# A change to a kernel

A Trainium2 kernel in raw Bass. Each change is traced through the code before it is run; then its result is given, and at the end why.

## The inputs

From the reference program:

~~~python
D_MODEL = 1024
BATCH = 1
SEQ = 512
DEPTH = 2
HEAD_DIM = 64
MLA_HEADS = 6
MLA_NOPE = 64
MLA_ROPE = 32
MLA_V = 64
MLA_Q_LORA = 256
MLA_KV_LORA = 128
NSA_HEADS = 6
NSA_KV_HEADS = 2
NSA_GROUP = NSA_HEADS // NSA_KV_HEADS
NSA_BRANCHES = 3
CMP_LEN = 32
CMP_STRIDE = 16
CMP_HIDDEN = 128
SEL_LEN = 64
SEL_TOPK = 16
WINDOW = 512
SB_HEADS = 4
D_MIX = MLA_HEADS * MLA_V + NSA_HEADS * HEAD_DIM + SB_HEADS * HEAD_DIM
D_FF = 2816
ROPE_THETA = 500000.0
PARTIAL_ROT = HEAD_DIM // 4
Q_BLOCK = 128
EPS = 1e-6
NEG_INF = -1e30
FORCE_SCORE = 1e4
NSA_KV_W = NSA_KV_HEADS * HEAD_DIM
IN_WIDTHS = (MLA_Q_LORA, MLA_KV_LORA, MLA_ROPE,
             NSA_HEADS * HEAD_DIM,
             NSA_KV_W, NSA_KV_W, NSA_KV_W, NSA_KV_W, NSA_KV_W, NSA_KV_W,
             NSA_HEADS * NSA_BRANCHES,
             SB_HEADS * HEAD_DIM, SB_HEADS * HEAD_DIM, SB_HEADS * HEAD_DIM)
D_IN = sum(IN_WIDTHS)
DEPTH_2 = 1
CHUNK = 128
GM_GROUPS = 8
GM_GROUP_DIM = 64
WINDOW_2 = 128
Q_HEADS = 8
def setup_inputs(seed=0):
    out = dict(first_inputs(seed))
    for name, value in second_inputs(seed + 1).items():
        if name != "x":
            out[name + "_2"] = value
    return out
def setup_inputs(seed=0):
    import zlib
    import numpy as np
    out = dict(_drawn_inputs(seed))
    spreads = {}
    factors = {'mla_q_norm': 5.514,
     'mla_kv_norm': 4.479,
     'nsa_gate_bias': 4.326,
     'nsa_cmp_pos_k': 8.0,
     'ffn2_norm': 2.926,
     'attn_norm_g_2': 3.288,
     'gm_v_norm_g_2': 6.896,
     'gm_b_spatial_2': 6.128,
     'attn_sinks_2': 61.112,
     'ffn_norm_g_2': 2.679,
     'router_group_b_2': 3.308,
     'router_expert_b_2': 32.913}
    for name, (base, spread) in spreads.items():
        noise = np.random.default_rng([zlib.crc32(name.encode()), seed]).standard_normal(out[name].shape)
        drawn = base * np.exp(spread * noise) if base else spread * noise
        out[name] = __import__('jax').numpy.asarray(drawn.astype(out[name].dtype))
    for name, factor in factors.items():
        out[name] = (out[name] * factor).astype(out[name].dtype)
    return out
~~~

## The kernel

This version passes the check below. Parts that the changes do not touch are left out, as marked.

~~~python
from contextlib import ExitStack
import numpy as np
import concourse.bass as bass
from concourse import mybir
ALU = mybir.AluOpType
ACT = mybir.ActivationFunctionType
AX = mybir.AxisListType
F32 = mybir.dt.float32
F32R = mybir.dt.float32r
P = 128
S = 512
D = 1024
KC = D // P
TB = S // P
# ... lines 15 to 18 left out
FS = 256
GC = 0.7978845608028654
HD = 64
C_CQ, C_CKV, C_KR, C_NQ, C_KC, C_VC, C_KS, C_VS, C_KW, C_VW, C_G, C_SQ, C_SK, C_SV, C_END = (
    int(v) for v in np.cumsum([0, 256, 128, 32, 384, 128, 128, 128, 128, 128, 128, 18, 256, 256, 256]))
_CONST = {}
# ... lines 25 to 87 left out
MIX = (
# ... lines 89 to 96 left out
    + [("uq", 0, 12, "act"), ("kn", 0, 13, "act"), ("uq", 1, 12, "act"), ("rope", 0, None, "dve")]
    + [j for h in range(1, 5) for j in (("kn", h, 13, "act"), ("uq", h + 1, 12, "act"), ("rope", h, None, "dve"))]
    + [("kn", 5, 13, "act"), ("mv", 0, 13, "act"), ("rope", 5, None, "dve"), ("mv", 1, 13, "act")]
# ... lines 100 to 106 stand in the diff
           ("sb", 3), ("p", 7)] + [("q", c) for c in range(KC)]
OUT_T = {j: T_LIN + len(HEADS) + i for i, j in enumerate(OUT_SEQ)}
T_MIX = T_LIN + len(HEADS) + len(OUT_SEQ)
# ... lines 110 to 113 left out
NHD = len(HEADS)
TLF = TL - NHD
N_SPLIT = 10
LAST_TICKET = {}
# ... lines 118 to 124 stand in the diff
GELU_IN_AT = {("rope", 9): 1, ("rope", 0): 0}
GELU_AT = {("sv", 1): 1, ("uq", 2): 0}
GELU_OUT_AT = {("rope", 12): 1, ("rope", 2): 0}
LAST_TICKET[10] = TICKET["xs_k", 0]
LAST_TICKET[11] = TICKET["rope", 12]
P_LOAD, Q_LOAD = (14, 15, 16, 18), 17
# ... lines 131 to 135 left out
SLOT_DMAS = [2 * NSL + sum(MIX_DMAS[s::3]) for s in range(3)]
SB_PLACE = {0: (0, 0), 1: (1, P), 2: (2, 0), 3: (1, 0)}
UNITS = []
for _kind, _h in HEADS:
    for _i in range(TB):
        br = ["mla"] if _kind == "mla" else ["cmp", "sel", "win"]
        for _b in br:
# ... lines 143 to 149 stand in the diff
def run_slices(eng, n, up_step, down_step):
    up_step(0, 0)
    with eng.Fori(0, (n - 1) // 2) as i:
# ... lines 153 to 157 left out
def build(nc, a, out):
    with ExitStack() as ctx:
        def sb(name, shape):
            return ctx.enter_context(nc.sbuf_tensor(name, shape, F32))
        def sem(name):
            return ctx.enter_context(nc.semaphore(name))
        const = sb("const", [P, _CN])
        def cst(name, rows=P, lo=0, hi=None):
            c0, c1 = _CONST[name]
            return const[0:rows, c0 + lo:(c1 if hi is None else c0 + hi)]
        ident = cst("ident")
# ... lines 169 to 186 left out
        place_of["probs"] = nc.sbuf_base
        probs = sb("probs", [P, 3, S])
        probs_T = sb("probs_T", [P, 2, S])
# ... lines 190 to 192 left out
        cmp_w2 = sb("cmp_w2", [P, 2, HD])
        hid_cmp = sb("hid_cmp", [P, 2, 62])
        cmp_t = sb("cmp_t", [P, 4, 62])
        bias_c = sb("bias_c", [P, 2])
# ... lines 197 to 203 stand in the diff
        rel = sb("rel", [32, 8])
        bs = sb("bs", [8, P])
        rw = sb("rw", [P, KC, 20])
        rb = sb("rb", [P, 20])
        lg = sb("lg", [P, TB, 20])
        rx = sb("rx", [P, 14, TB, 16])
# ... lines 210 to 223 left out
        def view(*dims):
            n = int(np.prod(dims))
            v = arena[:, off[0]:off[0] + n]
            off[0] += n
            if len(dims) == 2:
                v = v.rearrange("p (a b) -> p a b", b=dims[1])
            return v
        q6 = view(6, S)
        k6 = view(6, S)
        mv = view(TB, 384)
        nq = view(3, S)
        nk = view(4, S)
        vsw = view(2 * TB, P)
        vs, vw = (vsw.rearrange("p (b t) d -> p b t d", t=2)[:, :, t, :] for t in range(2))
        sq_T = view(2, S)
        sk_T = view(2, S)
        sv = view(TB, 256)
        pairs, pos_at, cmp_in = [], [], []
        for _ in range(2):
            first = off[0]
            pairs.append(view(2, S))
            pos_at.append(view(16, 2)[:, :, 0])
            cmp_in.append(first)
        assert cmp_in[1] + 2 * S + 31 + 16 * 30 < 18000
# ... lines 248 to 254 stand in the diff
        sig_b = arena[:, 0:KC * S].rearrange("p (a b) -> p a b", b=S)
        bias_t = view(8, 256)
        gv = view(S)
        ab_at = off[0]
        ab_T = view(8, S)
# ... lines 260 to 262 left out
        ws_n = probs_T[:, :, :].rearrange("p a (b c) -> p (a b) c", c=P)
        rrow = rx[0:8, :, :, :].rearrange("p a b c -> p (a b c)")[:, 0:384]
        gelu_t = [probs[:, c, :] for c in range(2)]
# ... lines 266 to 326 left out
        acc = [ctx.enter_context(nc.psum_tensor(f"acc{i}", [P, S], F32)) for i in range(2)]
        score = [ctx.enter_context(nc.psum_tensor(f"score{i}", [P, S], F32)) for i in range(4)]
        turn = [ctx.enter_context(nc.psum_tensor(f"turn{i}", [P, S], F32)) for i in range(2)]
# ... lines 330 to 344 left out
        w_loaded = [sem(f"w_loaded{s}") for s in range(3)]
        small_loaded = sem("small_loaded")
        acc_full = sem("acc_full")
# ... lines 348 to 386 left out
        pt_ready = sem("pt_ready")
# ... lines 388 to 407 left out
        rel_stored = sem("rel_stored")
        bias_loaded = sem("bias_loaded")
# ... lines 410 to 415 stand in the diff
        ab_split = sem("ab_split")
        merged_hi_ready = sem("merged_hi_ready")
# ... lines 418 to 474 left out
        def dmajor(name, p=P):
            return a[name].rearrange("l (c p) f -> l p c f", p=p)
        w_gate = [dmajor("ffn1_w_gate"), dmajor("ffn2_w_gate")]
        w_up = [dmajor("ffn1_w_up"), dmajor("ffn2_w_up")]
        w_down = [dmajor("ffn1_w_down"), dmajor("ffn2_w_down")]
        w_in, w_out = dmajor("w_in"), dmajor("w_out")
        w_uq, w_ukv = dmajor("mla_w_uq"), dmajor("mla_w_ukv")
        x_tok = a["x"].rearrange("a (b p) d -> p (a b) d", p=P)
# ... lines 483 to 489 stand in the diff
        X_ROWS = {"g": 4, "u": 4, "d": 2}
        def s3(s, c, n):
            return slot[s][:, 0:c * n].rearrange("p (c n) -> p c n", n=n)
        SECOND = ([("u", 0), ("u", 256), ("q", 0), ("v", 0), ("v", 256), ("q", 256), ("kv", 0)]
# ... lines 494 to 500 stand in the diff
                 + [("q", c, 2) for c in range(2)] + [("v", b, 3 + b // 2) for b in range(4)]
                 + [("q", c, 5) for c in range(2, 4)] + [("k", 0, 6), ("vtok", 0, 6)]
# ... lines 503 to 505 left out
                 + [("pa", c, 15 + c // 4) for c in range(8)]
                 + [("pb", c, 17 + c // 4) for c in range(8)]
# ... lines 508 to 511 left out
        T2 = {(n, i): j for j, (n, i, _) in enumerate(SEC_T)}
        LAST2 = {ld: j for j, (_, _, ld) in enumerate(SEC_T) if ld is not None}
# ... lines 514 to 516 left out
        def _(sp):
# ... lines 518 to 554 left out
            def ffn(l, ph):
                def load(s, sl, ap):
# ... lines 557 to 560 left out
                    sp.dma_start(s3(s, KC, FS) if s < 2 else s3(2, 2, D), ap).then_inc(w_loaded[s], 16)
# ... lines 562 to 569 left out
            def mix_loads(l):
                wi = w_in[l]
                def cols(s, c0, n, at_=0, w=256):
                    sp.dma_start(s3(s, KC, w)[:, :, at_:at_ + n], wi[:, :, c0:c0 + n]).then_inc(w_loaded[s], 16)
                for n in range(NLM):
# ... lines 575 to 616 left out
                    elif n == 12:
                        sp.dma_start(s3(s, 2, 576), w_uq[l]).then_inc(w_loaded[s], 16)
                    elif n == 13:
                        sp.dma_start(s3(s, 1, 768), w_ukv[l]).then_inc(w_loaded[s], 16)
                    elif n < 12:
                        w1 = a["nsa_cmp_w1_k" if n == 11 else "nsa_cmp_w1_v"][l].rearrange("(c q d) j -> q d c j", q=2, d=HD)
                        for q in range(2):
# ... lines 624 to 630 stand in the diff
                ffn(l, 0)
                mix_loads(l)
                ffn(l, 1)
# ... lines 634 to 636 left out
            for n, (name, c0) in enumerate(SECOND):
# ... lines 638 to 645 left out
                if name == "q":
                    for c in range(2):
                        for g in range(2):
# ... lines 649 to 657 stand in the diff
                    first = {"u": 0, "v": 512, "kv": 1536, "gate": 1792}[name]
                    sp.dma_start(s3(s, KC, 256), w_in2[:, :, first + c0:first + c0 + 256]
                                 ).then_inc(w_loaded[s], 16)
            sp.wait_ge(acc_full, full_at(L, 0, T2["wo", KC - 1] + 1))
# ... lines 662 to 705 left out
        L = DEPTH
        OUT_HEADS = [("mla", h) for h in range(6)] + [("nsa", h) for h in range(6)]
        ROPES = ([(q6[0:96, h, :], "mla", ("uq", h)) for h in range(6)]
# ... lines 709 to 723 left out
        for i in range(6):
            EVAC["uq", i] = (q6[0:96, i, :], 96.0 ** -0.5)
            EVAC["kn", i] = (k6[0:HD, i, :], 1.0)
        for i in range(TB):
            EVAC["mv", i] = (mv[:, i, :], 1.0)
        def taken(eng, l, base, n):
            eng.wait_ge(acc_free[n % 2], free_at(l, base, n + 2))
        def unit_info(n):
            kind, h, i, br, first, last = UNITS[n]
            blk = slice(i * P, (i + 1) * P)
# ... lines 734 to 764 stand in the diff
        @block.tensor
        def _(pe):
            mm = nc.tensor.matmul
            def acc_wait(l, base, n):
                pe.wait_ge(acc_free[n % 2], free_at(l, base, n))
                return acc[n % 2]
            def slot_wait(s, l, n_dmas):
                pe.wait_ge(w_loaded[s], at(l, 16 * SLOT_DMAS[s], 16 * n_dmas))
            def window_bias():
                pe.wait_ge(const_loaded, 16)
                pe.wait_ge(params_loaded, N_PARAMS)
                mm(turn[1][0:8, 0:384], rel[:, :], cst("bucket_rows", rows=32), start=True, stop=True
                   ).then_inc(rel_full, 1)
            def sum_squares(k, sq, n_direct):
# ... lines 779 to 782 left out
                mm(turn[0][:, :], cst("ones"), sums, start=False, stop=True).then_inc(ssq_full, 1)
            def slices(l, ph):
                base, gub = (B1, B2)[ph], ph * 2 * NSL
                def half(sl, w):
# ... lines 787 to 792 left out
                    hi, lo = [t[:, :].rearrange("p (c n) -> p c n", n=FS) for t in (w_hi[w], w_lo[w])]
# ... lines 794 to 815 left out
                def down(sl, par, last):
# ... lines 817 to 819 left out
                    hi, lo = [t[:, :].rearrange("p (c n) -> p c n", n=D) for t in (w_hi[tile], w_lo[tile])]
# ... lines 821 to 856 left out
            def by_token(ps, s, width, col, n, blocks, n_k=KC, src=h_T):
                for j, b in enumerate(blocks):
                    for kc in range(n_k):
                        m = mm(ps[:, j * n:(j + 1) * n], src[:, kc, b * P:(b + 1) * P],
                               s3(s, n_k, width)[:, kc, col:col + n], start=kc == 0, stop=kc == n_k - 1)
                return m
            def attend(l, per, u0, n_units, info, s_done, fr, fbase, head0):
                def scores(n):
                    u = info(n)
                    if n >= 4:
                        pe.wait_ge(s_done, at(l, per, u0 + n - 3))
                    mm(score[n % 4][:, 0:u["w"]], u["q"], u["k"], start=True, stop=True).then_inc(s_full, 1)
                def turns(n):
                    u = info(n)
# ... lines 871 to 890 stand in the diff
                AHEAD = 3
                for n in range(min(AHEAD, n_units)):
# ... lines 893 to 900 left out
            def mix(l):
                def compress(kv, j0, j1):
                    name, ld = (("xs_k", 11), ("xs_v", 10))[kv]
                    if j0 == 0:
                        slot_wait(ld % 3, l, NSL + sum(MIX_DMAS[ld % 3:ld + 1:3]))
# ... lines 906 to 915 left out
                for n, (name, i, ld, who) in enumerate(MIX):
                    if ld is not None and ld < N_SPLIT:
                        pe.wait_ge(mix_w_split, at(l, N_SPLIT, ld + 1))
                    elif ld is not None:
                        s = ld % 3
                        slot_wait(s, l, NSL + sum(MIX_DMAS[s:ld + 1:3]))
# ... lines 922 to 929 left out
                    if (name, i) == ("kc", 0):
# ... lines 931 to 934 left out
                        mm(turn[1][:, :], cst("ones"), probs[:, 2, :], start=True, stop=True).then_inc(lssq_full, 1)
# ... lines 936 to 974 left out
                    elif name == "rope":
                        t, kind, _ = ROPES[i]
# ... lines 977 to 1026 left out
                def out_first(c):
# ... lines 1028 to 1033 left out
                    for kc in range(6):
                        cols = slice(kc * 256 + (c % 2) * P, kc * 256 + (c % 2) * P + P)
                        hi, lo = out_hi[j % 2][:, cols], out_lo[P_LOAD[j] % 3][:, cols]
# ... lines 1037 to 1065 left out
                slot_wait(ld % 3, l, NSL + sum(MIX_DMAS[ld % 3:ld + 1:3]))
# ... lines 1067 to 1109 left out
            def chunk_of(ps, ld, width, col, hi, lo, kcs, n_k, ready=None, sem_=h_split):
# ... lines 1111 to 1125 left out
            def linear2(n, name, i, ld, kcs=range(KC), ready=None):
                ps = acc_wait(L, 0, n) if kcs[0] == 0 else acc[n % 2]
                pe.wait_ge(sec_split, ld + 1)
                hi, lo = (h_hi, h_lo) if name == "u" else mix_h
# ... lines 1130 to 1145 left out
            def sliding_and_gates():
                u0 = L * NU
                def scores(n):
# ... lines 1149 to 1151 left out
                    mm(score[n % 2][:, 0:u["w"]], u["q"], u["k"], start=True, stop=True).then_inc(s_full, 1)
                def turns(n):
                    u = swa_info(n)
                    pe.wait_ge(p_ready, u0 + n + 1)
                    if n >= 2:
                        pe.wait_ge(pt_ready, u0 + n - 1)
                    for j in range(len(u["v"])):
                        m = nc.tensor.transpose(turn[n % 2][:, j * P:(j + 1) * P],
                                                probs[:, n % 3, j * P:(j + 1) * P], ident)
                    m.then_inc(t_full, 1)
                def values(n):
                    u = swa_info(n)
                    t = u["head"]
                    if u["begin"] and t >= 2:
# ... lines 1166 to 1176 stand in the diff
                scores(0)
                scores(1)
                half_gate(0)
# ... lines 1180 to 1192 left out
            for n, (name, i, ld) in enumerate(SEC_T):
# ... lines 1194 to 1199 left out
                if name in ("u", "q", "k"):
                    linear2(n, name, i, ld, ready={("u", 0): 3 * KC * L, ("q", 0): 3 * KC * L + KC}.get((name, i)))
                    if (name, i) == ("u", 0):
# ... lines 1203 to 1205 left out
                        mm(turn[1][:, :], cst("ones"), o_T[:, KC - 1, :], start=False, stop=True).then_inc(ssq_full, 1)
                    if (name, i) == ("u", 3):
                        pe.wait_ge(summed, 3 * L + 2)
                        mm(turn[0][:, :], cst("ones"), gated2[0], start=True, stop=True).then_inc(ssq_full, 1)
# ... lines 1210 to 1233 left out
                elif name in ("pa", "pb"):
                    c0 = 0 if name == "pa" else 4
                    if i == 0:
                        pe.wait_ge(ab_split, c0 + 4)
# ... lines 1238 to 1242 left out
                elif name == "route":
                    for kc in range(KC):
                        if kc == 2:
# ... lines 1246 to 1248 left out
                            mm(turn[0][:, :], cst("ones"), route_sq[KC - 1], start=False, stop=True).then_inc(ssq_full, 1)
# ... lines 1250 to 1255 left out
                elif name == "rank":
                    every = member[:, :, :].rearrange("p b e -> p (b e)")
                    mm(score[3][:, 64:128], cst("ones"), every, start=True, stop=True).then_inc(counts_full, 1)
# ... lines 1259 to 1274 left out
            def gate_or_up(t, bank, n, q):
                for j in range(2):
                    pe.wait_ge(x_lo_ready[t], n * 2 + j + 1)
                    hi, lo = (w[t][j][:, :].rearrange("p (c f) -> p c f", f=XF) for w in (x_hi, x_lo))
# ... lines 1279 to 1289 left out
            def down_x(n, extra=None):
                pe.wait_ge(xhid_split, n + 1)
                pe.wait_ge(yslot_ready, n + 1)
                for j in range(2):
# ... lines 1294 to 1298 left out
                    hi, lo = (w[t][j][:, :].rearrange("p (c d) -> p c d", d=D) for w in (x_hi, x_lo))
# ... lines 1300 to 1350 left out
        def _(act):
            fn = nc.scalar.activation
            def split_weights(l, ph, w, sl, tile=None):
                tile = w if tile is None else tile
                dmas = ph * (NSL + sum(MIX_DMAS[w::3]))
                act.wait_ge(w_loaded[w], at(l, 16 * SLOT_DMAS[w], 16 * dmas + sl * 16 + 16))
                fn(w_hi[tile][:, :], slot[w][:, :], ACT.Copy).then_inc(w_hi_ready[w], 1)
            def split_mix(l, n):
                dmas = NSL + sum(MIX_DMAS[n % 3:n + 1:3])
                act.wait_ge(w_loaded[n % 3], at(l, 16 * SLOT_DMAS[n % 3], 16 * dmas))
# ... lines 1361 to 1363 left out
                fn(mix_w[n % 2][0][:, 0:w], slot[n % 3][:, 0:w], ACT.Copy).then_inc(mix_w_hi_ready, 1)
            def split_second(n):
                s = n % 3
                act.wait_ge(w_loaded[s], 16 * (L * SLOT_DMAS[s] + sum(SEC_DMAS[s:n + 1:3])))
                if n >= 3:
                    act.wait_ge(acc_full, full_at(L, 0, LAST2[n - 2] + 1))
                fn(sec_hi(n)[:, :], slot[s][:, :], ACT.Copy).then_inc(sec_hi_ready, 1)
            def norm_both():
                k = 3 * L
                split_second(0)
                for c in range(KC):
                    act.wait_ge(x_final, k * KC + c + 1)
                    fn(h_hi[:, c, :], x_T[:, c, :], ACT.Copy, scale=g_both[:, 1, c:c + 1]).then_inc(h_hi_ready, 1)
                    fn(h_T[:, c, :], x_T[:, c, :], ACT.Square).then_inc(squared, 1)
                act.drain()
                for c in range(KC):
                    fn(o_T[:, c, :], h_T[:, c, :], ACT.Copy, scale=g_both[:, 0, c:c + 1]).then_inc(squared, 1)
# ... lines 1381 to 1384 left out
                fn(rt[:, :], rt[:, :], ACT.Exp, scale=-0.5).then_inc(rstd_ready, 1)
                split_second(2)
                for c in range(KC):
                    act.wait_ge(h_ready, c + 1)
                    fn(mix_h[0][:, c, :], h_T[:, c, :], ACT.Copy).then_inc(h_hi_ready, 1)
                split_second(3)
            def row_scale(k):
# ... lines 1392 to 1394 left out
                fn(rstd[:, :], rstd[:, :], ACT.Exp, scale=-0.5).then_inc(rstd_ready, 1)
# ... lines 1396 to 1408 left out
            def slices(l, ph):
                gub, fb = ph * 2 * NSL, (F1, F2)[ph]
                def step(sl):
# ... lines 1412 to 1424 left out
                    for c in range(2):
                        fn(et[:, c, :], gated[c], ACT.Tanh, scale=0.5).then_inc(sig_ready, 1)
# ... lines 1427 to 1432 left out
            def attend(l, per, u0, n_units, info, fr, fbase, head0, dest, sink):
                def exps(n):
                    u = info(n)
# ... lines 1436 to 1439 left out
                    src = probs[:, n % 3, 0:w] if sink else score[st][:, 0:w]
                    m = fn(probs[:, n % 3, 0:w], src, ACT.Exp, bias=stats[:, 0, st:st + 1],
                           accum_out=stats[:, 1, st:st + 1])
                    if sink:
                        m = fn(stats[:, 3, st:st + 1], sinks[:, u["h"]:u["h"] + 1], ACT.Exp,
# ... lines 1445 to 1456 stand in the diff
                        t, c = head0 + u["head"], u["head"] // 2
                        act.wait_ge(pv_done, at(l, per, u0 + n + 1))
                        fn(dest[u["out"], c, :], acc[t % 2][u["out"], :], ACT.Copy
                           ).then_inc(acc_free[t % 2], 1)
                        if u["head"] % 2 == 1:
                            act.drain()
                            fn(o_hi[:, c, :], dest[:, c, :], ACT.Copy).then_inc(o_hi_ready, 1)
# ... lines 1464 to 1472 left out
            def mix(l):
                split_mix(l, 1)
                row_scale(l * 3 + 1)
                for n, (name, i, ld, who) in enumerate(MIX):
                    if who == "act":
                        act.wait_ge(acc_full, mix_full(l, n + 1))
                        if name == "cmp":
# ... lines 1480 to 1486 stand in the diff
                                cols = slice(j * 256, (j + 1) * 256)
                                m = fn(t[:, cols], acc[n % 2][:, cols], ACT.Copy, scale=rstd_T[:, 2 * i + j:2 * i + j + 1])
                        else:
                            t, sc = EVAC[name, i]
                            m = fn(t, acc[n % 2][0:t.shape[0], 0:t.shape[1]], ACT.Copy, scale=sc)
# ... lines 1492 to 1494 left out
                    if (name, i) in GELU_AT:
                        act.wait_ge(gelu_pre, at(l, 2, 2 - GELU_AT[name, i]))
                        fn(cmp_t[:, 2, :], cmp_t[:, 1, :], ACT.Tanh, scale=GC).then_inc(gelu_exp, 1)
# ... lines 1498 to 1502 left out
                    if (name, i) == ("ckv", 0):
                        taken(act, l, BM, n)
                        fn(probs[:, :, :], lora[:, 0:3, :], ACT.Square).then_inc(lsq_ready, 1)
                    if (name, i) == ("ks", 0):
# ... lines 1507 to 1510 left out
                        fn(et[:, :, :], et[:, :, :], ACT.Exp, scale=-0.5).then_inc(lrstd_ready, 1)
                    if name == "gate":
                        taken(act, l, BM, n)
                        fn(gates_e[:, :, :], gates[:, :, :], ACT.Exp, scale=-1.0).then_inc(gate_exp, 1)
                attend(l, NU, 0, NU, unit_info, l, BM, T_LIN, o_T, False)
                def split_out(j):
                    ld = P_LOAD[j]
                    act.wait_ge(w_loaded[ld % 3], at(l, 16 * SLOT_DMAS[ld % 3], 16 * (NSL + sum(MIX_DMAS[ld % 3:ld + 1:3]))))
                    if j >= 2:
                        act.wait_ge(acc_full, mix_full(l, OUT_T["p", 2 * j - 3] + 1))
                    fn(out_hi[j % 2][:, :], slot[ld % 3][:, 0:1536], ACT.Copy).then_inc(out_hi_ready, 1)
# ... lines 1522 to 1540 left out
                def sb_out(h):
# ... lines 1542 to 1544 left out
                    fn(o_T[r, 6 + h // 2, :], acc[t % 2][r, :], ACT.Copy).then_inc(acc_free[t % 2], 1)
# ... lines 1546 to 1582 left out
            def gelu_tanh(j):
                act.wait_ge(gelu_pre, 2 * L + j + 1)
                fn(gelu_t[j % 2][:, :], gelu_t[j % 2][:, :], ACT.Tanh, scale=2 * GC).then_inc(gelu_exp, 1)
            def sliding_and_gates():
# ... lines 1587 to 1595 left out
                def evac_turn(n):
# ... lines 1597 to 1600 left out
                    fn(probs_T[:, n % 2, 0:w], turn[n % 2][:, 0:w], ACT.Copy).then_inc(pt_ready, 1)
# ... lines 1602 to 1620 left out
                for n in range(NSW):
# ... lines 1622 to 1626 left out
                    if n == SV_STEP:
                        for c in range(4):
                            act.wait_ge(ab_ready, 4)
                            fn(ab_hi[c], ab_T[:, c, :], ACT.Copy).then_inc(ab_hi_ready, 1)
# ... lines 1631 to 1634 left out
                for c in range(4, 8):
                    fn(ab_hi[c], ab_T[:, c, :], ACT.Copy).then_inc(ab_hi_ready, 1)
            TANH_AT = {("q", 0): (0,), ("q", 1): (1,), ("v", 0): (2,), ("v", 1): (3,), ("v", 2): (4, 5), ("v", 3): (6, 7)}
            for n, (name, i, ld) in enumerate(SEC_T):
                if (name, i) == ("gate", 0):
                    sliding_and_gates()
                if name in ("v", "q", "k", "vtok"):
                    act.wait_ge(acc_full, full_at(L, 0, n + 1))
                    ps = acc[n % 2][:, :]
                    if name == "v":
                        b, hf = i % 2, i // 2
                        m = fn(vtok[:, 2 * b:2 * b + 2, hf * 256:(hf + 1) * 256],
                               ps.rearrange("p (a b) -> p a b", b=256), ACT.Copy, scale=0.5)
# ... lines 1648 to 1654 stand in the diff
                if ld is not None and name != "gate" and LAST2[ld] == n and 3 < ld + 2 < NSEC:
                    split_second(ld + 2)
                for j in TANH_AT.get((name, i), ()):
                    gelu_tanh(j)
                if name == "k":
                    act.wait_ge(ssq_full, 3 * L + 2)
                    fn(rstd[:, :], turn[0][:, :], ACT.Ln, scale=1.0 / D, bias=eps[:, :])
                    act.wait_ge(ln_pre, 1)
                    fn(lnst[:, 2, :], lnst[:, 1, :], ACT.Ln, scale=1.0 / 512, bias=eps[:, :])
                    act.drain()
                    fn(rstd[:, :], rstd[:, :], ACT.Exp, scale=-0.5).then_inc(rstd_ready, 1)
                    fn(lnst[:, 3, :], lnst[:, 2, :], ACT.Exp, scale=-0.5).then_inc(ln_rstd, 1)
                if name == "pb":
                    act.wait_ge(merged_ready, i + 1)
                    fn(merged_hi[:, i, :], sig_a[:, i, :], ACT.Copy).then_inc(merged_hi_ready, 1)
                if name == "route":
                    k = 3 * L + 2
                    for c in range(KC):
                        act.wait_ge(x_final, k * KC + c + 1)
                        fn(route_sq[c], x_T[:, c, :], ACT.Square).then_inc(squared, 1)
                        fn(h_T[:, c, :], x_T[:, c, :], ACT.Copy, scale=gains[:, k, c:c + 1]).then_inc(h_ready, 1)
# ... lines 1676 to 1680 left out
                    for j in range(2 * TB):
                        act.wait_ge(htok_full, j + 1)
                        fn(h_tok[:, j // 2, (j % 2) * S:(j % 2 + 1) * S], turn[j % 2][:, :], ACT.Copy,
                           scale=rstd_T[:, j // 2:j // 2 + 1]).then_inc(htok_ready, 1)
# ... lines 1685 to 1688 left out
            def split_x(t, n):
                for j in range(2):
                    act.wait_ge(x_loaded_w[t][j], n * 16 + 16)
                    fn(x_hi[t][j][:, :], x_raw[t][j], ACT.Copy).then_inc(x_hi_ready[t], 1)
# ... lines 1693 to 1697 left out
            def hidden_out(n):
                act.wait_ge(xhid_turned, n + 1)
                fn(xhid_hi[:, :, :], turn[0][:, :].rearrange("p (c t) -> p c t", t=P), ACT.Copy).then_inc(xhid_hi_ready, 1)
# ... lines 1701 to 1707 left out
            def step(n, q, first=False, last=None, fresh=False):
# ... lines 1709 to 1713 left out
                fn(sig, score[q][:, :], ACT.Tanh, scale=0.5).then_inc(xsig_ready, 1)
# ... lines 1715 to 1720 left out
                else:
                    for j in range(2):
                        act.wait_ge(xe_loaded[j], last * 16 + 16)
                        fn(x_hi["g"][j][:, :], x_raw["g"][j], ACT.Copy).then_inc(xe_hi_ready, 1)
# ... lines 1725 to 1729 left out
            fn(rx[:, 1, :, 0:4], rx[:, 0, :, 0:4], ACT.Exp).then_inc(route_exp, 1)
            act.wait_ge(route_pre, 2)
            fn(rx[:, 11, :, 0:1], rx[:, 10, :, 0:1], ACT.Exp).then_inc(route_exp, 1)
# ... lines 1733 to 1753 left out
            for n in range(2 * TB):
                act.wait_ge(x_turned, n + 1)
                fn(x_rows[:, n // 2, (n % 2) * S:(n % 2 + 1) * S], turn[n % 2][:, :], ACT.Copy).then_inc(xtok_ready, 1)
            fn(fin[:, 1, :], eps[:, :].broadcast_to([P, TB]), ACT.Sqrt)
            act.drain()
            for b in range(TB):
                act.wait_ge(fin_pre, b + 1)
                fn(y_got[:, 2 * b + 1, :], y_got[:, 2 * b, :], ACT.Square, accum_out=fin[:, 0, b:b + 1])
                if b % 2 == 1:
                    two = slice(b - 1, b + 1)
                    act.drain()
                    fn(fin[:, 1, two], fin[:, 0, two], ACT.Sqrt, scale=1.0 / D, bias=eps[:, :]).then_inc(fin_rstd, 1)
        @block.vector
        def _(dve):
# ... lines 1768 to 1782 left out
            def low(l, nth, c):
                hi, lo = mix_h if nth == 1 else (h_hi, h_lo)
# ... lines 1785 to 1804 left out
            def window_row():
# ... lines 1806 to 1808 left out
                V.tensor_tensor(rrow, turn[1][0:8, 0:384], cst("window_row", rows=8), ALU.add).then_inc(relrow_ready, 1)
# ... lines 1810 to 1947 left out
            def mix(l):
# ... lines 1949 to 1966 left out
                for n, (name, i, ld, who) in enumerate(MIX):
# ... lines 1968 to 1995 left out
                    elif name == "rope":
                        t, kind, _ = ROPES[i]
# ... lines 1998 to 2006 left out
                        elif i >= 11:
# ... lines 2008 to 2012 left out
                            V.memset(nk[HD:P, own, :], 0.0).then_inc(rope_ready, 1)
# ... lines 2014 to 2040 left out
                def add_out(part, c):
                    t = OUT_T[part, c]
                    dve.wait_ge(acc_full, mix_full(l, t + 1))
                    V.tensor_tensor(x_T[:, c, :], acc[t % 2][:, :], x_T[:, c, :], ALU.add).then_inc(acc_free[t % 2], 1)
# ... lines 2045 to 2089 left out
            def route(n, ps):
# ... lines 2091 to 2110 left out
                V.tensor_tensor(member[:, :, :], rx[:, 7, :, :], rx[:, 9, :, :], ALU.add).then_inc(member_ready, 1)
# ... lines 2112 to 2114 left out
                for k in range(2):
                    V.tensor_tensor(id_vals[:, TB * k:TB * k + TB, :].rearrange("p b (e t) -> p b e t", t=2),
                                    rx[:, 7 + 2 * k, :, :].unsqueeze(3).broadcast_to([P, TB, NX, 2]),
                                    tok[:, k].unsqueeze(2).broadcast_to([P, TB, NX, 2]), ALU.mult)
            def route_weights():
                dve.wait_ge(route_exp, 1)
                V.tensor_reduce(rx[:, 12, :, 6:7], rx[:, 1, :, 0:4], AX.X, ALU.add)
                dve.wait_ge(route_exp, 2)
                V.tensor_scalar(rx[:, 12, :, 7:8], rx[:, 11, :, 0:1], 1.0, None, ALU.add)
                dve.drain()
                V.tensor_tensor(rx[:, 12, :, 7:8], rx[:, 12, :, 7:8], rx[:, 12, :, 6:7], ALU.mult)
                dve.drain()
                V.reciprocal(rx[:, 12, :, 8:9], rx[:, 12, :, 7:8])
                dve.drain()
# ... lines 2129 to 2134 stand in the diff
                dve.wait_ge(xt_full, c + 1)
                V.tensor_copy(x_T[:, c, :], turn[c % 2][:, :]).then_inc(x_final, 1)
                dve.drain()
# ... lines 2138 to 2247 left out
            def sliding_and_gates():
# ... lines 2249 to 2275 left out
                for n in range(NSW):
# ... lines 2277 to 2284 left out
                    if n == SV_STEP:
                        for i in range(4):
                            t = T2["sv", i]
                            dve.wait_ge(acc_full, full_at(L, 0, t + 1))
                            V.tensor_tensor(ab_T[:, i, :], acc[t % 2][:, :], u_T[:, i, :], ALU.mult
# ... lines 2290 to 2297 left out
                for c in range(4, 8):
                    ab_low(c)
# ... lines 2300 to 2305 stand in the diff
                     ("v", 3): ((gelu_at, 6), (gelu_out, 5), (gelu_at, 7), (gelu_out, 6)), ("q", 2): ((gelu_out, 7),)}
            for n, (name, i, ld) in enumerate(SEC_T):
                ps = acc[n % 2]
                if (name, i) == ("gate", 0):
                    sliding_and_gates()
                    taken(dve, L, 0, T2["gate", 14])
                    taken(dve, L, 0, T2["gate", 15])
                if name in ("pa", "pb", "wo", "routet"):
                    dve.wait_ge(acc_full, full_at(L, 0, n + 1))
                if name == "pa":
                    V.scalar_tensor_tensor(sig_a[:, i, :], sig_a[:, i, :], 1.0, ps[:, :], ALU.add, ALU.mult
                                           ).then_inc(acc_free[n % 2], 1)
                elif name == "pb":
# ... lines 2319 to 2323 left out
                    if i >= 1:
                        merged_low(i - 1)
# ... lines 2326 to 2331 stand in the diff
                if (name, i) == ("pb", 7):
                    merged_low(7)
# ... lines 2334 to 2399 left out
            def step(n, q, first=False, last=None):
# ... lines 2401 to 2411 left out
                V.scalar_tensor_tensor(xhid, xhid, 0.5, score[2 + q][:, :], ALU.mult, ALU.mult).then_inc(xhid_ready, 1)
# ... lines 2413 to 2466 left out
        def _(pool):
# ... lines 2468 to 2470 left out
            pool.dma_start(rel_dram, rrow.unsqueeze(1).broadcast_to([8, P, 384])).then_inc(rel_stored, 16)
            pool.wait_ge(rel_stored, 16)
            pool.wait_ge(acc_full, full_at(L, 0, T2["u", 1] + 1))
# ... lines 2474 to 2523 left out
~~~

## The check

Each version is built for the chip and then run in the instruction-level simulator with its race detector on. The run must end, and the outputs must be finite and agree with the reference within bounds. A version can fail by a data race, a semaphore race, a deadlock, NaN or inf, wrong values, a read of memory that it has not written, or a refusal by the build. The simulator fills memory that was never written with NaN and refuses most reads of bytes that still belong to an earlier tile. The race detector takes semaphore waits and drains, with what follows from them, as order. Queue order serves between TensorE's matmuls and transposes, except in the row-tile case below; on another engine it does not order a compute instruction's write after an earlier compute instruction's read, whatever the distance. It also counts as data races, when nothing orders them, two engines on one PSUM bank and 32-partition quadrant, reads included; two matmuls from different row tiles of one tiling mode into one bank and quadrant; and two Pool instructions in which different Q7 cores both read or both write the same 16 partitions, the cores being counted from each operand's start partition. A wait on an engine's compute instruction covers its earlier compute instructions. Most reads of SBUF or PSUM bytes last written under another tensor's name are refused, padding included.

## Change 1, to the kernel above

~~~diff
--- before.py
+++ after.py
@@ -100,7 +100,8 @@
     + [("rope", 6, None, "dve"), ("mv", 2, 13, "act"), ("mv", 3, 13, "act"), ("cmp", 0, None, "act")]
 )
 TICKET = {(j[0], j[1]): i for i, j in enumerate(MIX)}
-HEADS = [("mla", h) for h in range(6)] + [("nsa", h) for h in range(6)]
+NSA_ORDER = (0, 3, 1, 4, 2, 5)
+HEADS = [("mla", h) for h in range(6)] + [("nsa", h) for h in NSA_ORDER]
 SB_HEADS = 4
 T_LIN = len(MIX)
 OUT_SEQ = [("p", 0), ("p", 1), ("p", 2), ("p", 3), ("sb", 0), ("p", 4), ("sb", 1), ("p", 5), ("p", 6), ("sb", 2),
@@ -118,7 +119,7 @@
 for _i, _j in enumerate(MIX):
     if _j[2] is not None:
         LAST_TICKET[_j[2]] = _i
-MIX_DMAS = [1, 3, 4, 3, 1, 2, 1, 1, 1, 1, 2, 2, 1, 1, 1, 1, 1, 1, 1]
+MIX_DMAS = [1, 3, 4, 3, 1, 2, 1, 1, 1, 1, 2, 2, 1, 1, 3, 3, 3, 1, 3]
 W_OUT0 = 14
 NLM = len(MIX_DMAS)
 COMPRESS_AFTER = {("sk", 1): (1, 0, 8), ("rope", 8): (1, 8, 16), ("sv", 1): (0, 0, 8), ("rope", 11): (0, 8, 16)}
@@ -143,7 +144,8 @@
             UNITS.append((_kind, _h, _i, _b, _b == br[0], _b == br[-1]))
 NU = len(UNITS)
 NSA_HALF = lambda h: (h // 3, h % 3)
-SWA_UNITS = [(h, i) for h in range(8) for i in range(TB)]
+SWA_ORDER = (0, 4, 1, 5, 2, 6, 3, 7)
+SWA_UNITS = [(h, i) for h in SWA_ORDER for i in range(TB)]
 NX = 16
 XF = 512
 XG = 2048
@@ -197,7 +199,7 @@
         stats = sb("stats", [P, 4, 4])
         gates = sb("gates", [P, TB, 18])
         gates_e = sb("gates_e", [P, TB, 18])
-        vcmp = sb("vcmp", [31, 2, HD])
+        vcmp = sb("vcmp", [P, 2, HD])
         kcmp_T = sb("kcmp_T", [P, 2, 31])
         lnst = sb("lnst", [P, 4, TB])
         sinks = sb("sinks", [P, 8])
@@ -248,7 +250,7 @@
         off[0] = 2048
         vtok = view(TB, S)
         q2 = view(4, S)
-        k2 = view(S)
+        k2 = [view(S), rx[:, :, :, :].rearrange("p a b c -> p (a b c)")[:, 0:S]]
         v2 = view(TB, P)
         sig_a_at = off[0]
         sig_a = view(KC, S)
@@ -410,6 +412,7 @@
         merged_ready = sem("merged_ready")
         sec_hi_ready = sem("sec_hi_ready")
         sec_split = sem("sec_split")
+        keys_padded = sem("keys_padded")
         swa_free = [sem(f"swa_free{i}") for i in range(2)]
         ab_ready = sem("ab_ready")
         ab_hi_ready = sem("ab_hi_ready")
@@ -483,7 +486,7 @@
         y_tok = out.rearrange("a (b p) d -> p (a b) d", p=P)
         x_in = o_T[:, :, :].rearrange("p a b -> p (a b)").rearrange("p (b d) -> p b d", d=D)
         w_in2, w_out2 = dmajor("w_in_2")[0], dmajor("w_out_2")[0]
-        w_pa, w_pb = dmajor("w_proj_a_2")[0], dmajor("w_proj_b_2")[0]
+        w_pa = dmajor("w_proj_a_2")[0]
         x_src = {"g": a["expert_w_gate_2"].rearrange("a e (p c) f -> (a e) p c f", c=KC),
                  "u": a["expert_w_up_2"].rearrange("a e (p c) f -> (a e) p c f", c=KC),
                  "d": a["expert_w_down_2"].rearrange("a e (p c) d -> (a e) p c d", c=4)}
@@ -494,7 +497,7 @@
                   + [("gate", c) for c in range(0, 2048, 256)]
                   + [("pa", 0), ("pa", 512), ("pb", 0), ("pb", 512)]
                   + [("wo", c) for c in range(0, 1024, 256)])
-        SEC_DMAS = [4 if n == "q" else 1 for n, _ in SECOND]
+        SEC_DMAS = [{"q": 4, "pb": 2}.get(n, 1) for n, _ in SECOND]
         NSEC = len(SECOND)
         SEC_T = ([("wst", b, None) for b in range(2)]
                  + [("u", c, c // 2) for c in range(4)]
@@ -624,7 +627,13 @@
                             sp.dma_start(s3(s, 16, P)[q * HD:(q + 1) * HD], w1[q]).then_inc(w_loaded[s], 16)
                     elif n != Q_LOAD:
                         j = P_LOAD.index(n)
-                        sp.dma_start(s3(s, 6, 256), w_out[l][:, 0:6, j * 256:(j + 1) * 256]).then_inc(w_loaded[s], 16)
+                        oc = slice(j * 256, (j + 1) * 256)
+                        sp.dma_start(s3(s, 6, 256)[:, 0:3, :], w_out[l][:, 0:3, oc]).then_inc(w_loaded[s], 16)
+                        for g in range(2):
+                            r0 = 384 + 192 * g
+                            sp.dma_start(s3(s, 6, 256)[g * HD:(g + 1) * HD, 3:6, :],
+                                         a["w_out"][l, r0:r0 + 192, oc].rearrange("(c p) f -> p c f", p=HD)
+                                         ).then_inc(w_loaded[s], 16)
                     else:
                         sp.dma_start(s3(s, 2, D), w_out[l][:, 6:8, :]).then_inc(w_loaded[s], 16)
             for l in range(DEPTH):
@@ -649,9 +658,13 @@
                             h = c0 // 128 + c + 4 * g
                             sp.dma_start(s3(s, KC, 256)[:, :, 128 * c + 64 * g:128 * c + 64 * g + 64],
                                          w_in2[:, :, 1024 + HD * h:1024 + HD * h + HD]).then_inc(w_loaded[s], 16)
-                elif name in ("pa", "pb"):
-                    sp.dma_start(s3(s, 4, 512), (w_pa if name == "pa" else w_pb)[:, :, c0:c0 + 512]
-                                 ).then_inc(w_loaded[s], 16)
+                elif name == "pa":
+                    sp.dma_start(s3(s, 4, 512), w_pa[:, :, c0:c0 + 512]).then_inc(w_loaded[s], 16)
+                elif name == "pb":
+                    for g in range(2):
+                        sp.dma_start(s3(s, 4, 512)[g * HD:(g + 1) * HD, :, :],
+                                     a["w_proj_b_2"][0, 256 * g:256 * (g + 1), c0:c0 + 512]
+                                     .rearrange("(c p) f -> p c f", p=HD)).then_inc(w_loaded[s], 16)
                 elif name == "wo":
                     sp.dma_start(s3(s, KC, 256), w_out2[:, :, c0:c0 + 256]).then_inc(w_loaded[s], 16)
                 else:
@@ -734,31 +747,32 @@
             w = (i + 1) * P
             if kind == "mla":
                 q, k = q6[0:96, h, blk], k6[0:96, h, 0:w]
-                v = [mv[:, j, h * HD:(h + 1) * HD] for j in range(i + 1)]
+                v = [mv[:, j, (h // 2) * P:(h // 2 + 1) * P] for j in range(i + 1)]
+                at_head = h
             else:
                 g, c = NSA_HALF(h)
                 q = nq[:, c, blk]
                 if br == "cmp":
                     w = 31
-                    k, v = kcmp_T[:, g, :], [vcmp[:, g, :]]
+                    k, v = kcmp_T[:, g, :], [vcmp[:, :, :].rearrange("p a b -> p (a b)")]
                 else:
                     k = nk[:, K_TILE[br][g], 0:w]
                     vt = vs if br == "sel" else vw
-                    v = [vt[:, j, g * HD:(g + 1) * HD] for j in range(i + 1)]
+                    v = [vt[:, j, :] for j in range(i + 1)]
+                at_head = 6 + NSA_ORDER.index(h)
             return dict(q=q, k=k, v=v, w=w, i=i, h=h, br=br, first=first, last=last,
-                        out=slice((h % 2) * HD, (h % 2) * HD + HD), blk=blk,
-                        head=(0 if kind == "mla" else 6) + h,
+                        out=slice((at_head % 2) * HD, (at_head % 2) * HD + HD), blk=blk,
+                        head=at_head,
                         end=last and i == TB - 1, begin=first and i == 0)
         def swa_info(n):
             h, i = SWA_UNITS[n]
             g, c = h // 4, h % 4
             lo = max(0, i - 1)
-            r = slice(g * HD, (g + 1) * HD)
-            return dict(q=q2[r, c, i * P:(i + 1) * P], k=k2[r, lo * P:(i + 1) * P],
-                        v=[v2[:, j, g * HD:(g + 1) * HD] for j in range(lo, i + 1)],
+            return dict(q=q2[:, c, i * P:(i + 1) * P], k=k2[g][:, lo * P:(i + 1) * P],
+                        v=[v2[:, j, :] for j in range(lo, i + 1)],
                         w=(i + 1 - lo) * P, i=i, h=h, first=True, last=True, br="swa",
-                        out=slice((h % 2) * HD, (h % 2) * HD + HD), blk=slice(i * P, (i + 1) * P),
-                        head=h, end=i == TB - 1, begin=i == 0)
+                        out=slice(g * HD, (g + 1) * HD), blk=slice(i * P, (i + 1) * P),
+                        head=2 * c + g, end=i == TB - 1, begin=i == 0)
         K_TILE = {"sel": (1, 0), "win": (2, 3)}
         NSW = len(SWA_UNITS)
         U2 = DEPTH * NU
@@ -871,20 +885,18 @@
                     pe.wait_ge(p_ready, at(l, per, u0 + n + 1))
                     if n >= 2:
                         pe.wait_ge(pt_ready, at(l, per, u0 + n - 1))
-                    w = min(u["w"], P)
                     for j in range(len(u["v"])):
-                        m = nc.tensor.transpose(turn[n % 2][0:w, j * P:(j + 1) * P],
-                                                probs[:, n % 3, j * P:j * P + w], ident)
+                        m = nc.tensor.transpose(turn[n % 2][:, j * P:(j + 1) * P],
+                                                probs[:, n % 3, j * P:(j + 1) * P], ident)
                     m.then_inc(t_full, 1)
                 def values(n):
                     u = info(n)
-                    w = min(u["w"], P)
                     t = head0 + u["head"]
                     if u["begin"]:
                         acc_wait(fr, fbase, t)
                     pe.wait_ge(pt_ready, at(l, per, u0 + n + 1))
                     for j, v in enumerate(u["v"]):
-                        m = mm(acc[t % 2][u["out"], u["blk"]], v[0:w, :], probs_T[0:w, n % 2, j * P:(j + 1) * P],
+                        m = mm(acc[t % 2][:, u["blk"]], v, probs_T[:, n % 2, j * P:(j + 1) * P],
                                start=u["first"] and j == 0, stop=u["last"] and j == len(u["v"]) - 1,
                                skip_group_check=True)
                     m.then_inc(pv_done, 1)
@@ -1166,11 +1178,12 @@
                         pe.wait_ge(swa_free[t % 2], t // 2)
                     pe.wait_ge(pt_ready, u0 + n + 1)
                     for j, v in enumerate(u["v"]):
-                        m = mm(score[2 + t % 2][u["out"], u["blk"]], v, probs_T[:, n % 2, j * P:(j + 1) * P],
+                        m = mm(score[2 + t % 2][:, u["blk"]], v, probs_T[:, n % 2, j * P:(j + 1) * P],
                                start=j == 0, stop=j == len(u["v"]) - 1, skip_group_check=True)
                     m.then_inc(pv_done, 1)
                 taken(pe, L, 0, T2["vtok", 0])
                 taken(pe, L, 0, T2["k", 0])
+                pe.wait_ge(keys_padded, 1)
                 def half_gate(m):
                     g = m // 2
                     linear2(T2["gate", g], "gate", g, 7 + g // 2, range(4 * (m % 2), 4 * (m % 2) + 4))
@@ -1445,12 +1458,11 @@
                                bias=stats[:, 0, st:st + 1])
                     m.then_inc(exp_ready, 1)
                 def evac_turn(n):
-                    u = info(n)
-                    r, w = min(u["w"], P), len(u["v"]) * P
+                    w = len(info(n)["v"]) * P
                     act.wait_ge(t_full, at(l, per, u0 + n + 1))
                     if n >= 2:
                         act.wait_ge(pv_done, at(l, per, u0 + n - 1))
-                    fn(probs_T[0:r, n % 2, 0:w], turn[n % 2][0:r, 0:w], ACT.Copy).then_inc(pt_ready, 1)
+                    fn(probs_T[:, n % 2, 0:w], turn[n % 2][:, 0:w], ACT.Copy).then_inc(pt_ready, 1)
                 def head_out(n):
                     u = info(n)
                     if u["end"]:
@@ -1480,7 +1492,8 @@
                             for g in range(2):
                                 r = slice(g * HD, (g + 1) * HD)
                                 fn(kcmp_T[r, g, :], acc[n % 2][r, 0:31], ACT.Copy, scale=0.5)
-                            m = fn(vcmp.rearrange("p a b -> p (a b)"), acc[n % 2][0:31, 64:192], ACT.Copy, scale=0.5)
+                            m = fn(vcmp[0:31, :, :].rearrange("p a b -> p (a b)"), acc[n % 2][0:31, 64:192], ACT.Copy,
+                                   scale=0.5)
                         elif name in ("vsw", "sv"):
                             t, _ = EVAC[name, i]
                             for j in range(2):
@@ -1648,7 +1661,9 @@
                     elif name == "q":
                         m = fn(q2[:, i, :], ps, ACT.Copy, scale=HD ** -0.5)
                     elif name == "k":
-                        m = fn(k2, ps, ACT.Copy)
+                        for g in range(2):
+                            r = slice(g * HD, (g + 1) * HD)
+                            m = fn(k2[g][r, :], acc[n % 2][r, :], ACT.Copy)
                     elif name == "vtok":
                         m = fn(v2.rearrange("p a b -> p (a b)"), ps, ACT.Copy)
                     m.then_inc(acc_free[n % 2], 1)
@@ -2129,6 +2144,7 @@
                 V.tensor_tensor(rx[:, 12, :, 9:10], rx[:, 12, :, 8:9], rx[:, 11, :, 0:1], ALU.mult)
             V.memset(eps_sq[:, :], EPS * EPS)
             V.memset(kcmp_T[:, :, :], 0.0)
+            V.memset(vcmp[:, :, :], 0.0)
             V.memset(arena[:, cmp_in[1] + 2 * S:18000], 0.0)
             V.memset(eps[:, :], EPS).then_inc(eps_ready, 1)
             for c in range(KC):
@@ -2300,6 +2316,11 @@
             def gelu_at(j):
                 taken(dve, L, 0, T2["u", j] if j < 4 else T2["v", 2 + (j - 4) // 2])
                 gelu_in(j)
+            def pad_keys():
+                taken(dve, L, 0, T2["u", 3])
+                dve.wait_ge(rel_stored, 16)
+                V.memset(k2[0][HD:P, :], 0.0)
+                V.memset(k2[1][0:HD, :], 0.0).then_inc(keys_padded, 1)
             GELU2 = {("q", 0): ((gelu_at, 0),), ("q", 1): ((gelu_at, 1), (gelu_out, 0)),
                      ("v", 0): ((gelu_at, 2), (gelu_out, 1)), ("v", 1): ((gelu_at, 3), (gelu_out, 2)),
                      ("v", 2): ((gelu_at, 4), (gelu_out, 3), (gelu_at, 5), (gelu_out, 4)),
@@ -2326,6 +2347,7 @@
                 for part, j in GELU2.get((name, i), ()):
                     part(j)
                 if (name, i) == ("q", 2):
+                    pad_keys()
                     center()
                 if ld is not None and name != "gate" and LAST2[ld] == n and 3 < ld + 2 < NSEC:
                     split_second(ld + 2)
~~~

### Trace

1. Hunks in order.
 - NSA_ORDER: HEADS order and so UNITS.
 - MIX_DMAS: entries 14, 15, 16, 18 become 3.
 - SWA_ORDER: unit order in the sliding part.
 - vcmp: 31 to 128 partitions.
 - k2: two tiles, an arena view and the first 512 floats of `rx`.
 - keys_padded: new semaphore.
 - w_pb removed; SEC_DMAS "pb" = 2.
 - w_out loads: three DMAs; "pb" loads: two.
 - unit_info, swa_info: v is 128 wide, new `out`, `head`, `k`.
 - attend on PE: full transposes and full PV output in `acc`.
 - sliding values: full output in `score[2 + t % 2]`, plus a wait on keys_padded.
 - ACT: full evac_turn, vcmp rows 0:31, k evacuated in halves.
 - DVE: memset of vcmp, `pad_keys` at ("q", 2).

2. NSA head order. Index 2c+g of (0,3,1,4,2,5) is 3g+c: index 0 is head 0 (g0,c0), 1 is head 3 (g1,c0), 3 is head 4, 5 is head 5. `at_head = 6 + NSA_ORDER.index(h)` gives 6..11 in exactly the order UNITS issues. Tickets `t = head0 + u["head"]` thus still rise by one, and acc banks alternate. `out` is the half `at_head % 2` = g. Since v is `vt[:, j, :]` with kv head g in columns 64g..64g+63, M=128 output rows 64g.. hold the wanted head. For MLA, `(h//2)*P` plus half h%2 gives columns 64h; the last, h=5, takes 256:384 of 384.

3. Do the output weights follow? head_out puts index 2c+g in chunk 3+c, half g. The load uses `r0 = 384 + 192 * g` and "(c p) f -> p c f" with p=64: partition half g, chunk 3+c is row 384+192g+64c, which is head 3g+c. Middle case: c=1, g=1 is row 640, head 4. The rows end before 384+192+192=768, where the sb chunk 6 begins. Chunks 0:3 remain MLA. All of the 1536 slot columns on 128 partitions are written by the three DMAs.

4. DMA counts. MIX_DMAS indices: 0..13 unchanged, 14,15,16 = 3,3,3, 17 = 1, 18 = 3; that matches `P_LOAD = (14, 15, 16, 18)`, `Q_LOAD = 17`. SLOT_DMAS and each printed wait take `sum(MIX_DMAS[...])`, e.g. load 14 on slot 2. Could a wait pass with only part landed? The Trainium skill, on DMA completion, warns that in-flight DMAs sharing a semaphore mix their partial counts. Here each wait asks for the total of all DMAs issued on that slot up to and including the load, so reaching it needs every one in full. SEC_DMAS follows likewise for "pb" through split_second. The slot-reuse waits of the SP queue stand in omitted lines.

5. "pb" rows: half g, chunk c from row 256g+64c, head 4g+c; `c0:c0+512` wide; both halves fill the `s3(s, 4, 512)` tile. swa_info writes head 4g+c to `head = 2c+g`, half g. SWA_ORDER (0,4,1,5,2,6,3,7) gives head = 0,1,2,...,7 in sequence, so `swa_free[t % 2], t // 2` for t>=2 remains correct: t=2 waits for 1, t=7 waits for 3. `sinks[:, u["h"]...]` keeps the true head. The sliding DVE bias index and the NSA gate index are in omitted lines; before the change `head` and `h` agreed there (up to the offset 6), so only those lines could tell.

6. Full-width PV and PSUM bits. Previously head t wrote one 64-row half; now it writes four quadrants of `acc[t % 2]`. At `begin`, acc_wait has the whole bank returned by ticket t-2. `start` for block i clears bits on the whole bank, but blocks run one after another: cmp, sel, win for i=0, then i=1, so no open group is lost, and the data of earlier blocks stays. The unused half is finite garbage that head_out never reads. No half of that bank has another owner under the ticket scheme. In the sliding part score[2] and score[3] are likewise handed over whole by swa_free.

7. cmp units: scores are 31 wide, so exps write `probs[:, n%3, 0:31]`, yet the transpose now reads 0:128. Are columns 31..127 written? The first cmp unit is n=24 (6 heads times 4 blocks of MLA precede), slot 0; unit 21 (head 5, i=1) wrote 256 columns there, and the `ACT.Square` fill of all of probs preceded it. Same tensor name, finite values, ordered through unit 21's p_ready. These turn into probs_T rows 31..127, evacuated by `fn(probs_T[:, n % 2, 0:w], turn[n % 2][:, 0:w]` with w=128.

8. Those rows meet vcmp rows 31..127. `V.memset(vcmp[:, :, :], 0.0)` writes all 128, and ACT overwrites only 0:31. Stale finite times zero is zero, so values hold. Order of memset against ACT's write: `eps_ready` is incremented by a later DVE memset, which covers it; kcmp_T depends on the same chain, though ACT's wait itself is omitted. Nothing writes rows 31.. afterwards, so layer 1 also sees zeros.

9. Sliding scores: K goes from 64 rows to 128. q2 chunk c has head c in rows 0:64 and head 4+c in 64:128 (`h = c0 // 128 + c + 4 * g`). k2[0] must be zero in 64:128 and k2[1] zero in 0:64. pad_keys zeroes exactly those; ACT writes k2[0][0:64] and k2[1][64:128]. Disjoint, no race between the two. PE waits `taken(pe, L, 0, T2["k", 0])` and `keys_padded` >= 1, both before scores(0).

10. k2[1] lies in `rx` (14*4*16 = 896 floats, 512 used) over `rrow`, rows 0:8, columns 0:384. Is the memset ordered after the Pool DMA reading rrow? `dve.wait_ge(rel_stored, 16)` is the full completion of `pool.dma_start(rel_dram, rrow...)`. ACT's part is rows 64:128, outside rrow. Later route writes to rx follow matmuls that PE issues after the scores, so they come after the reads. Every view carries the name rx.

11. k2[0]: arena floats 6144..6655, formerly mv block 0 and part of block 1. The memset is at ("q", 2), earlier than ACT's k evacuation. Who may still read there? `taken(dve, L, 0, T2["u", 3])` means u 3's matmuls are finished, hence all earlier PE reads, the layers' included. Buffers whose arena places are in omitted lines could only matter between u 3 and k.

12. Deadlock? pad_keys needs u 3 freed, already demanded at ("v", 1) by gelu_at(3), and rel_stored, which depends on window_row on DVE and window_bias on PE. Their call sites are omitted, but Pool itself waits rel_stored before `T2["u", 1]`, which points to an early place. No later instruction is needed by the wait.

13. Operand rules: the memset at partition 64 with 64 rows and PV with K=M=128 into 128 columns of fp32 stay within one bank. Transposes write full 128x128 blocks, j at most 3, within 512 columns. vcmp takes no more bytes per partition.

14. Weighing: no fault followed to a failure. The riskiest new access is k2[1] over rrow in rx; `dve.wait_ge(rel_stored, 16)` closes it. The residue is omitted lines that may index by `head` (bias, gates) and arena aliases, which would give F or B. A pass is forecast.

Verdict before the run: it passes the check (chance of passing: 82 in 100).

### Result

The version passed the check. It also gave the right result on a Trainium2 chip.

## Why change 1 passed

A near version failed with a data race:

~~~text
RaceCondition: Single-core race (core 0)
WRITE(rx) without proper synchronization with prior op READ(rx) that updates rel_stored to 16, but this WRITE only waited on rel_stored >= 0. The prior op is SDMA packets on SWDGE queue 0 (qPoolDynamic) engines 0,1,2,3,4,5,6,7 (#0 on engine 0).
Prior Instruction I-17204 :  PL DMACopy wait:S[acc_full]>=143 out=[dt.float32@rel_scratch_set:[[384, 1024], [1, 1], [1, 384]]] in=[dt.float32@rx_set:[[896, 8], [0, 128], [1, 384]]] queue=qPoolDynamic mode=Copy oob_is_err=True cce_op=AluOpType.bypass single_packet=False ant_dge_precooked=False  update:S[rel_stored]+=16
[cut]
~~~

From that version to this one:

~~~diff
--- before.py
+++ after.py
@@ -2319,4 +2319,5 @@
             def pad_keys():
                 taken(dve, L, 0, T2["u", 3])
+                dve.wait_ge(rel_stored, 16)
                 V.memset(k2[0][HD:P, :], 0.0)
                 V.memset(k2[1][0:HD, :], 0.0).then_inc(keys_padded, 1)
~~~

The fragile place is the new second key tile. `k2[1]` is the first 512 floats of `rx`, and `rrow` is rows 0:8, columns 0:384 of that same tensor. So `V.memset(k2[1][0:HD, :], 0.0)` overwrites the source of `pool.dma_start(rel_dram, rrow...)`.

Without the added line the only printed wait in `pad_keys` is `taken(dve, L, 0, T2["u", 3])`. That concerns an `acc` bank and does not show that a Pool DMA has finished reading. The near version's message names exactly this: WRITE(rx) against a READ(rx) by PL DMACopy I-17204, whose source is `[[896, 8], [0, 128], [1, 384]]`, with the write having waited only on `rel_stored >= 0`. The versions differ by `dve.wait_ge(rel_stored, 16)` alone.

The deciding rule is that, on the DMA's own semaphore, only the full increment, here 16, shows it is done; the Trainium skill says so on DMA completion, and the message asks for that same value.

The new rows of K are sound as well: `pad_keys` zeroes the half that ACT does not write, and PE waits on `keys_padded`. For the compressed branch, `V.memset(vcmp[:, :, :], 0.0)` makes rows 31 to 127 add nothing.

The trace in hindsight. Step 10 decided it: it found `rrow` under `k2[1]` and closed it with `dve.wait_ge(rel_stored, 16)`, the very line the near version lacked. 

Recounted: `rx` holds 14·4·16 = 896 floats, and `k2[0]` starts at 2048 + 2048 + 2048 = 6144, as step 11 says. Unit 21 is head 5, block 1, 256 wide, in slot 0, as in step 7.

Steps 4, 5, 8, 11 and 12 rested partly on left-out lines: slot reuse, bias and gate indices, ACT's wait before writing `vcmp`, arena aliases, and where `window_row` is called. For the check, the pass settles these doubts; the correct chip result is separate evidence.

To carry over. When a change lays a new tile over a buffer that an earlier DMA reads, check that the engine writing the tile is ordered after that DMA's full completion by semaphore waits or drains, its own or what follows from another engine's, and not only by a wait that says nothing of the DMA.
